# A change to a kernel

A Trainium2 kernel in Tile. Each change is traced through the code before it is run; then its result is given, and at the end why.

## The inputs

From the reference program:

~~~python
D_MODEL = 1024
BATCH = 1
SEQ = 2048
DEPTH = 1
CHUNK = 64
RET_HEADS = 4
RET_HEAD_DIM = D_MODEL // 8
RET_WIDTH = RET_HEADS * RET_HEAD_DIM
POOL_WINDOWS = (2, 4, 8, 16)
POOL_GROUPS = len(POOL_WINDOWS)
POOL_GROUP_DIM = D_MODEL // 8
POOL_WIDTH = POOL_GROUPS * POOL_GROUP_DIM
MIX_WIDTH = RET_WIDTH + POOL_WIDTH
IN_WIDTH = 4 * RET_WIDTH + POOL_WIDTH
D_FF = ((8 * D_MODEL // 3 + 127) // 128) * 128
CONV_WIDTH = 3
ROPE_BASE = 10000.0
LN_EPS = 1e-5
RMS_EPS = 1e-6
DEEPNORM_ALPHA = (2.0 * DEPTH) ** 0.25
DEEPNORM_BETA = (8.0 * DEPTH) ** -0.25
kernel_name = "hybrid_retention_pool_convffn_deepnorm"
_drawn_inputs = setup_inputs
def setup_inputs(seed: int = 0) -> dict:
    key = jax.random.key(seed)
    ks = jax.random.split(key, 20)
    f32 = jnp.float32
    L = DEPTH
    x = jax.random.normal(ks[0], (BATCH, SEQ, D_MODEL), f32)
    sd = D_MODEL ** -0.5
    w_qk = jax.random.normal(ks[1], (L, D_MODEL, 2 * RET_WIDTH), f32) * sd
    w_v = jax.random.normal(ks[2], (L, D_MODEL, RET_WIDTH), f32) * sd * DEEPNORM_BETA
    w_g = jax.random.normal(ks[3], (L, D_MODEL, RET_WIDTH), f32) * sd
    w_p = jax.random.normal(ks[4], (L, D_MODEL, POOL_WIDTH), f32) * sd * DEEPNORM_BETA
    w_in = jnp.concatenate([w_qk, w_v, w_g, w_p], axis=-1)
    w_pool = jax.random.normal(ks[5], (L, POOL_GROUPS, POOL_GROUP_DIM, POOL_GROUP_DIM), f32) * POOL_GROUP_DIM ** -0.5
    pool_scale = 1.0 + 0.1 * jax.random.normal(ks[6], (L, POOL_WIDTH), f32)
    w_out = jax.random.normal(ks[7], (L, MIX_WIDTH, D_MODEL), f32) * MIX_WIDTH ** -0.5 * DEEPNORM_BETA
    ln1_g = 1.0 + 0.05 * jax.random.normal(ks[8], (L, D_MODEL), f32)
    ln1_b = 0.02 * jax.random.normal(ks[9], (L, D_MODEL), f32)
    w_up = jax.random.normal(ks[10], (L, D_MODEL, 2 * D_FF), f32) * sd * DEEPNORM_BETA
    conv_w = jax.random.normal(ks[11], (L, CONV_WIDTH, D_FF), f32) * CONV_WIDTH ** -0.5
    conv_b = 0.02 * jax.random.normal(ks[12], (L, D_FF), f32)
    w_down = jax.random.normal(ks[13], (L, D_FF, D_MODEL), f32) * D_FF ** -0.5 * DEEPNORM_BETA
    ln2_g = 1.0 + 0.05 * jax.random.normal(ks[14], (L, D_MODEL), f32)
    ln2_b = 0.02 * jax.random.normal(ks[15], (L, D_MODEL), f32)
    return {"x": x, "w_in": w_in, "w_pool": w_pool, "pool_scale": pool_scale, "w_out": w_out,
            "ln1_g": ln1_g, "ln1_b": ln1_b, "w_up": w_up, "conv_w": conv_w, "conv_b": conv_b,
            "w_down": w_down, "ln2_g": ln2_g, "ln2_b": ln2_b}
def setup_inputs(seed=0):
    import zlib
    import numpy as np
    out = dict(_drawn_inputs(seed))
    spreads = {}
    factors = {'pool_scale': 3.073, 'ln1_b': 2.852, 'conv_b': 8.0, 'ln2_b': 2.869}
    for name, (base, spread) in spreads.items():
        noise = np.random.default_rng([zlib.crc32(name.encode()), seed]).standard_normal(out[name].shape)
        drawn = base * np.exp(spread * noise) if base else spread * noise
        out[name] = __import__('jax').numpy.asarray(drawn.astype(out[name].dtype))
    for name, factor in factors.items():
        out[name] = (out[name] * factor).astype(out[name].dtype)
    return out
~~~

## The kernel

This version passes the check below.

~~~python
import math
from contextlib import ExitStack
import numpy as np
import concourse.bass as bass
import concourse.tile as tile
from concourse import mybir
from concourse._compat import with_exitstack
from concourse.masks import make_identity
F32 = mybir.dt.float32
F32R = mybir.dt.float32r
AF = mybir.ActivationFunctionType
ALU = mybir.AluOpType
AX = mybir.AxisListType
P = 128
S = 2048
DM = 1024
H = 4
DFF = 2816
NF = DFF // P
KD = DM // P
TB = 512
NB = S // TB
NS = TB // P
L = 128
WINDOWS = (2, 4, 8, 16)
HALO = 16
LN_EPS = 1e-5
RMS_EPS = 1e-6
ALPHA = 2.0 ** 0.25
LOG_GAMMA = np.log(1.0 - 2.0 ** (-5.0 - np.arange(H, dtype=np.float32)))
GAMMA_L = [float(np.exp(np.float64(g) * L)) for g in LOG_GAMMA]
CHUNKS = ((0, 12), (12, 22))
@with_exitstack
def hybrid_block(ctx: ExitStack, tc: tile.TileContext, t: dict):
    nc = tc.nc
    const = ctx.enter_context(tc.tile_pool(name="const", bufs=1))
    big = ctx.enter_context(tc.tile_pool(name="big", bufs=1))
    wk = ctx.enter_context(tc.tile_pool(name="wk", bufs=2))
    mm = ctx.enter_context(tc.tile_pool(name="mm", bufs=4, space=bass.MemoryType.PSUM))
    dn = ctx.enter_context(tc.tile_pool(name="dn", bufs=4, space=bass.MemoryType.PSUM))
    def ps_mm():
        return mm.tile([P, 512], F32, name="ps")
    def ps_dn():
        return dn.tile([P, 512], F32, name="pd")
    def split(hi, lo, src):
        nc.scalar.copy(hi, src)
        nc.vector.tensor_tensor(lo, src, hi.bitcast(F32), ALU.subtract)
    def mm3(ps, l_hi, l_lo, r_hi, r_lo, start, stop):
        nc.tensor.matmul(ps, l_hi, r_hi, start=start, stop=False)
        nc.tensor.matmul(ps, l_hi, r_lo, start=False, stop=False)
        nc.tensor.matmul(ps, l_lo, r_hi, start=False, stop=stop)
    def weight(src):
        raw = big.tile([P, 1024], F32, name="raw", bufs=3)
        nc.sync.dma_start(raw, src)
        w = big.tile([P, 2, 1024], F32R, name="w", bufs=4)
        split(w[:, 0, :], w[:, 1, :], raw)
        return w
    ident = const.tile([P, P], F32, name="ident")
    make_identity(nc, ident)
    neg_half = const.tile([P, 4], F32, name="neg_half")
    nc.gpsimd.memset(neg_half, -0.5)
    state = const.tile([P, H, P], F32, name="state")
    p_halo = const.tile([P, 4, HALO], F32, name="p_halo")
    nc.gpsimd.memset(p_halo, 0.0)
    g_halo = const.tile([P, NF, 2], F32, name="g_halo")
    nc.gpsimd.memset(g_halo, 0.0)
    dmask = const.tile([P, H, P], F32, name="dmask")
    qdec = const.tile([P, H, P], F32, name="qdec")
    kdec = const.tile([P, H], F32, name="kdec")
    edge = const.tile([P, 4, HALO], F32, name="edge")
    pscale = const.tile([P, 4], F32, name="pscale")
    conv = const.tile([P, NF, 4], F32, name="conv")
    wpool = const.tile([P, 2, 4 * P], F32R, name="wpool")
    def load_consts():
        for dst, src in ((dmask, "dmask"), (qdec, "qdec"), (kdec, "kdec"), (edge, "edge"),
                         (pscale, "pool_scale"), (conv, "conv")):
            nc.scalar.dma_start(dst, t[src])
        raw = big.tile([P, 1024], F32, name="raw", bufs=3)
        nc.sync.dma_start(raw[:, :512], t["w_pool"])
        split(wpool[:, 0, :], wpool[:, 1, :], raw[:, :512])
    def row_stat_rstd(dst, var, n):
        nc.gpsimd.tensor_tensor(dst, var, neg_half[:, :n], ALU.pow)
    def load_x(b):
        xt = big.tile([P, 2, KD, TB], F32R, name="act")
        for k2 in range(KD // 2):
            raw = big.tile([P, 1024], F32, name="raw", bufs=3)
            nc.sync.dma_start(raw, t["xT"][b, :, 2 * k2:2 * k2 + 2, :])
            split(xt[:, 0, 2 * k2:2 * k2 + 2, :], xt[:, 1, 2 * k2:2 * k2 + 2, :],
                  raw.rearrange("p (k n) -> p k n", k=2))
        return xt
    def project(xt, w):
        ps = ps_mm()
        for k in range(KD):
            c = slice(k * P, (k + 1) * P)
            mm3(ps, w[:, 0, c], w[:, 1, c], xt[:, 0, k, :], xt[:, 1, k, :], k == 0, k == KD - 1)
        return ps
    def rope(ps, cos, sin, out):
        a = wk.tile([P, TB], F32, name="t1")
        nc.vector.tensor_tensor(a, ps, cos, ALU.mult)
        z = wk.tile([P, TB], F32, name="t2")
        nc.vector.tensor_tensor(z[64:128, :], ps[0:64, :], sin[0:64, :], ALU.mult)
        nc.vector.tensor_tensor(z[0:64, :], ps[64:128, :], sin[64:128, :], ALU.mult)
        nc.vector.tensor_tensor(out, a, z, ALU.add)
    def mixer(b, xt, mix):
        cos = big.tile([P, TB], F32, name="cos")
        nc.scalar.dma_start(cos, t["cos"][:, b * TB:(b + 1) * TB])
        sin = big.tile([P, TB], F32, name="sin")
        nc.scalar.dma_start(sin, t["sin"][:, b * TB:(b + 1) * TB])
        v = big.tile([P, NS, H * P], F32, name="v")
        wv = [weight(t["w_v"][i]) for i in range(4)]
        for s in range(NS):
            ps = ps_mm()
            for k in range(KD):
                c = slice((k % 2) * 512, (k % 2 + 1) * 512)
                w = wv[k // 2]
                tok = slice(s * P, (s + 1) * P)
                mm3(ps, xt[:, 0, k, tok], xt[:, 1, k, tok], w[:, 0, c], w[:, 1, c],
                    k == 0, k == KD - 1)
            nc.scalar.copy(v[:, s, :], ps)
        for h in range(H):
            q_t = wk.tile([P, TB], F32, name="t3")
            rope(project(xt, weight(t["w_q"][h])), cos, sin, q_t)
            k_t = wk.tile([P, TB], F32, name="t3")
            rope(project(xt, weight(t["w_k"][h])), cos, sin, k_t)
            retention(b, h, q_t, k_t, v, xt, mix)
            pooling(b, h, xt, mix)
    def retention(b, h, q_t, k_t, v, xt, mix):
        def blk(x):
            return x.rearrange("p (s i) -> p s i", s=NS)
        def over_blocks(x):
            return x.unsqueeze(1).broadcast_to([P, NS, P])
        hc = slice(h * P, (h + 1) * P)
        q_d = wk.tile([P, TB], F32, name="t4")
        nc.vector.tensor_tensor(blk(q_d), blk(q_t), over_blocks(qdec[:, h, :]), ALU.mult)
        ps_k = ps_dn()
        for s in range(NS):
            c = slice(s * P, (s + 1) * P)
            nc.tensor.transpose(ps_k[:, c], k_t[:, c], ident)
        k_d = wk.tile([P, TB], F32, name="t4")
        nc.scalar.activation(k_d, ps_k, AF.Copy, scale=kdec[:, h:h + 1])
        ps_s = ps_dn()
        for s in range(NS):
            c = slice(s * P, (s + 1) * P)
            nc.tensor.matmul(ps_s[:, c], k_t[:, c], q_t[:, c], start=True, stop=True)
        sc = wk.tile([P, TB], F32, name="t5", bufs=1)
        nc.vector.tensor_tensor(blk(sc), blk(ps_s), over_blocks(dmask[:, h, :]), ALU.mult)
        ps_kv = ps_dn()
        n_kv = NS if b < NB - 1 else NS - 1
        for s in range(n_kv):
            c = slice(s * P, (s + 1) * P)
            nc.tensor.matmul(ps_kv[:, c], k_d[:, c], v[:, s, hc], start=True, stop=True)
        mid = wk.tile([P, (NS - 1) * P], F32, name="t6", bufs=1)
        before = [state[:, h, :]] + [mid[:, s * P:(s + 1) * P] for s in range(NS - 1)]
        after = before[1:] + [state[:, h, :]]
        ps_o = ps_dn()
        for s in range(NS):
            c = slice(s * P, (s + 1) * P)
            first = b == 0 and s == 0
            nc.tensor.matmul(ps_o[:, c], sc[:, c], v[:, s, hc], start=True, stop=first)
            if not first:
                nc.tensor.matmul(ps_o[:, c], q_d[:, c], before[s], start=False, stop=True)
            if s < n_kv:
                if first:
                    nc.vector.tensor_copy(after[s], ps_kv[:, c])
                else:
                    nc.vector.scalar_tensor_tensor(after[s], before[s], GAMMA_L[h], ps_kv[:, c],
                                                   ALU.mult, ALU.add)
        sq = wk.tile([P, TB], F32, name="t7")
        nc.scalar.activation(sq, ps_o, AF.Square)
        ss = wk.tile([P, NS], F32, name="ss")
        nc.vector.tensor_reduce(ss, blk(sq), AX.X, ALU.add)
        nc.vector.tensor_scalar(ss, ss, 1.0 / P, RMS_EPS, ALU.mult, ALU.add)
        rstd = wk.tile([P, NS], F32, name="rstd")
        row_stat_rstd(rstd, ss, NS)
        rn = wk.tile([P, TB], F32, name="t7")
        nc.vector.tensor_tensor(blk(rn), blk(ps_o), rstd.unsqueeze(2).broadcast_to([P, NS, P]),
                                ALU.mult)
        ps_g = project(xt, weight(t["w_g"][h]))
        sg = wk.tile([P, TB], F32, name="t8")
        nc.scalar.activation(sg, ps_g, AF.Sigmoid)
        nc.vector.tensor_tensor(sg, sg, ps_g, ALU.mult)
        ps_t = ps_dn()
        for s in range(NS):
            c = slice(s * P, (s + 1) * P)
            nc.tensor.transpose(ps_t[:, c], rn[:, c], ident)
        m = wk.tile([P, TB], F32, name="t8")
        nc.vector.tensor_tensor(m, ps_t, sg, ALU.mult)
        mix[h] = big.tile([P, 2, TB], F32R, name="u", bufs=13)
        split(mix[h][:, 0, :], mix[h][:, 1, :], m)
    def pooling(b, g, xt, mix):
        w = WINDOWS[g]
        ps = project(xt, weight(t["w_p"][g]))
        n = HALO + TB
        pt = wk.tile([P, n], F32, name="t1")
        nc.scalar.copy(pt[:, HALO:], ps)
        nc.gpsimd.tensor_copy(pt[:, :HALO], p_halo[:, g, :])
        nc.gpsimd.tensor_copy(p_halo[:, g, :], pt[:, TB:])
        cur, half = pt, 1
        while half < w:
            nxt = wk.tile([P, n], F32, name="t2")
            lo = 2 * half - 1
            nc.gpsimd.tensor_tensor(nxt[:, lo:], cur[:, lo:], cur[:, lo - half:n - half], ALU.add)
            cur, half = nxt, 2 * half
        if b == 0:
            nc.vector.tensor_tensor(cur[:, HALO:2 * HALO], cur[:, HALO:2 * HALO], edge[:, g, :],
                                    ALU.mult)
        d = wk.tile([P, TB], F32, name="t8")
        nc.vector.scalar_tensor_tensor(d, cur[:, HALO:], 1.0 / w, pt[:, HALO:], ALU.mult,
                                       ALU.subtract)
        dd = big.tile([P, 2, TB], F32R, name="u", bufs=13)
        split(dd[:, 0, :], dd[:, 1, :], d)
        ps_y = ps_mm()
        c = slice(g * P, (g + 1) * P)
        mm3(ps_y, wpool[:, 0, c], wpool[:, 1, c], dd[:, 0, :], dd[:, 1, :], True, True)
        y = wk.tile([P, TB], F32, name="t8")
        nc.scalar.activation(y, ps_y, AF.Copy, scale=pscale[:, g:g + 1])
        mix[H + g] = big.tile([P, 2, TB], F32R, name="u", bufs=13)
        split(mix[H + g][:, 0, :], mix[H + g][:, 1, :], y)
    def load_gb(g, b):
        out = []
        for src in (g, b):
            r = big.tile([P, DM], F32, name="gb", bufs=2)
            nc.scalar.dma_start(r, t[src].partition_broadcast(P))
            out.append(r)
        return out
    def layernorm(y, gb):
        st = wk.tile([P, 2, 6], F32, name="st")
        for n in range(2):
            nc.vector.bn_stats(st[:, n, :], y[:, n * 512:(n + 1) * 512])
        mv = wk.tile([P, 2], F32, name="mv")
        nc.vector.bn_aggr(mv, st.rearrange("p a b -> p (a b)"))
        nc.vector.tensor_scalar_add(mv[:, 1:2], mv[:, 1:2], LN_EPS)
        rs = wk.tile([P, 1], F32, name="rs")
        row_stat_rstd(rs, mv[:, 1:2], 1)
        nc.vector.scalar_tensor_tensor(y, y, mv[:, 0:1], gb[0], ALU.subtract, ALU.mult)
        nc.vector.scalar_tensor_tensor(y, y, rs, gb[1], ALU.mult, ALU.add)
    def contract(acts, w_tiles, chunk, done):
        lo, hi = chunk
        for n in range(2):
            ws = [weight(w_tiles[n, i]) for i in range(lo // 2, hi // 2)]
            if n == 1 and (hi - lo) <= 8:
                order = [(f, s) for s in range(NS) for f in range(lo, hi)]
            else:
                order = [(f, s) for f in range(lo, hi) for s in range(NS)]
            pss = [ps_dn() for _ in range(NS)]
            for f, s in order:
                c = slice((f % 2) * 512, (f % 2 + 1) * 512)
                tok = slice(s * P, (s + 1) * P)
                a, w = acts[f], ws[(f - lo) // 2]
                mm3(pss[s], a[:, 0, tok], a[:, 1, tok], w[:, 0, c], w[:, 1, c],
                    f == lo, f == hi - 1)
                if f == hi - 1:
                    done(s, slice(n * 512, (n + 1) * 512), pss[s], n)
    def block(b):
        xt = load_x(b)
        if b == 0:
            load_consts()
        mix = {}
        mixer(b, xt, mix)
        ys = []
        for s in range(NS):
            y = big.tile([P, DM], F32, name="y", bufs=NS)
            r0 = b * TB + s * P
            nc.scalar.dma_start(y, t["x"][r0:r0 + P, :])
            ys.append(y)
        gb1 = load_gb("ln1_g", "ln1_b")
        x1 = None
        def mixed(s, cols, ps, n):
            nonlocal x1
            y = ys[s]
            nc.vector.scalar_tensor_tensor(y[:, cols], y[:, cols], ALPHA, ps, ALU.mult, ALU.add)
            if n == 0:
                return
            layernorm(y, gb1)
            if x1 is None:
                x1 = big.tile([P, 2, KD, TB], F32R, name="act")
            tok = slice(s * P, (s + 1) * P)
            for k4 in range(0, KD, 4):
                pt = ps_mm()
                for k in range(k4, k4 + 4):
                    nc.tensor.transpose(pt[:, (k - k4) * P:(k - k4 + 1) * P],
                                        y[:, k * P:(k + 1) * P], ident)
                split(x1[:, 0, k4:k4 + 4, tok], x1[:, 1, k4:k4 + 4, tok],
                      pt.rearrange("p (k i) -> p k i", k=4))
            nc.scalar.mul(y, y, ALPHA)
        contract(mix, t["w_out"], (0, KD), mixed)
        gb2 = load_gb("ln2_g", "ln2_b")
        def ffn_out(last):
            def done(s, cols, ps, n):
                y = ys[s]
                nc.vector.tensor_tensor(y[:, cols], y[:, cols], ps, ALU.add)
                if n == 1 and last:
                    layernorm(y, gb2)
                    r0 = b * TB + s * P
                    nc.gpsimd.dma_start(t["out"][r0:r0 + P, :], y)
            return done
        for chunk in CHUNKS:
            hs = {}
            for f in range(*chunk):
                hs[f] = up(b, f, x1)
            contract(hs, t["w_down"], chunk, ffn_out(chunk[1] == NF))
    def up(b, f, x1):
        wg = weight(t["w_gate"][f])
        wv = weight(t["w_val"][f])
        ps_g, ps_v = ps_mm(), ps_mm()
        pieces = (slice(0, 256), slice(256, 512)) if f == 0 else (slice(0, 512),)
        for sl in pieces:
            for ps, w in ((ps_g, wg), (ps_v, wv)):
                for k in range(KD):
                    c = slice(k * P, (k + 1) * P)
                    mm3(ps[:, sl], w[:, 0, c], w[:, 1, c], x1[:, 0, k, sl], x1[:, 1, k, sl],
                        k == 0, k == KD - 1)
        g = wk.tile([P, 2 + TB], F32, name="t1")
        nc.scalar.copy(g[:, 2:], ps_g)
        nc.gpsimd.tensor_copy(g[:, :2], g_halo[:, f, :])
        nc.gpsimd.tensor_copy(g_halo[:, f, :], g[:, TB:])
        z = wk.tile([P, TB], F32, name="t2")
        nc.scalar.activation(z, ps_g, AF.Identity, bias=conv[:, f, 3:4], scale=conv[:, f, 2:3])
        nc.vector.scalar_tensor_tensor(z, g[:, 1:1 + TB], conv[:, f, 1:2], z, ALU.mult, ALU.add)
        nc.vector.scalar_tensor_tensor(z, g[:, 0:TB], conv[:, f, 0:1], z, ALU.mult, ALU.add)
        sg = wk.tile([P, TB], F32, name="t3")
        nc.scalar.activation(sg, z, AF.Sigmoid)
        m = wk.tile([P, TB], F32, name="t4")
        nc.vector.tensor_tensor(m, z, ps_v, ALU.mult)
        nc.vector.tensor_tensor(m, m, sg, ALU.mult)
        u = big.tile([P, 2, TB], F32R, name="u", bufs=13)
        split(u[:, 0, :], u[:, 1, :], m)
        return u
    for b in range(NB):
        block(b)
def _tables():
    f32 = np.float32
    inv = (f32(10000.0) ** (-np.arange(0, P, 2, dtype=f32) / f32(P))).astype(f32)
    ang = np.arange(S, dtype=f32)[:, None] * inv[None, :]
    cos, sin = np.cos(ang).T, np.sin(ang).T
    lg = LOG_GAMMA.astype(np.float64)
    i = np.arange(L)
    scale = P ** -0.5
    seen = (i[:, None] // 64) <= (i[None, :] // 64)
    dist = np.abs(i[:, None] - i[None, :])
    dmask = np.stack([np.where(seen, scale * np.exp(g * dist), 0.0) for g in lg], axis=1)
    qdec = np.stack([np.exp(g * (i + 1.0)) for g in lg])
    kdec = np.stack([scale * np.exp(g * (L - 1.0 - i)) for g in lg], axis=1)
    pos = np.arange(1, HALO + 1)
    edge = np.stack([w / np.minimum(pos, w) for w in WINDOWS])
    return {
        "cos": np.concatenate([cos, cos]).astype(f32),
        "sin": np.concatenate([sin, -sin]).astype(f32),
        "dmask": dmask.astype(f32),
        "qdec": np.broadcast_to(qdec, (P, H, L)).astype(f32),
        "kdec": kdec.astype(f32),
        "edge": np.broadcast_to(edge, (P, 4, HALO)).astype(f32),
    }
def _layout(a):
    def stationary(w):
        return w.reshape(KD, P, -1, P).transpose(2, 1, 0, 3)
    def moving(w):
        return w.reshape(-1, 2, P, w.shape[1] // 512, 512).transpose(3, 0, 2, 1, 4)
    w_in = a["w_in"][0]
    q, k, v, g, p = (w_in[:, i * 512:(i + 1) * 512] for i in range(5))
    x = a["x"][0]
    conv = np.concatenate([a["conv_w"][0], a["conv_b"]], axis=0)
    return {
        "xT": x.reshape(NB, TB, KD, P).transpose(0, 3, 2, 1),
        "x": x,
        "w_q": stationary(q), "w_k": stationary(k), "w_g": stationary(g), "w_p": stationary(p),
        "w_v": moving(v)[0],
        "w_out": moving(a["w_out"][0]),
        "w_val": stationary(a["w_up"][0][:, :DFF]),
        "w_gate": stationary(a["w_up"][0][:, DFF:]),
        "w_down": moving(a["w_down"][0]),
        "w_pool": a["w_pool"][0].transpose(1, 0, 2),
        "pool_scale": a["pool_scale"][0].reshape(4, P).T,
        "conv": conv.reshape(4, NF, P).transpose(2, 1, 0),
        "ln1_g": a["ln1_g"][0], "ln1_b": a["ln1_b"][0],
        "ln2_g": a["ln2_g"][0], "ln2_b": a["ln2_b"][0],
    }
def kernel(**inputs):
    import concourse.bacc as bacc
    from concourse.bass_utils import run_bass_kernel_spmd
    arrays = _layout({k: np.asarray(v) for k, v in inputs.items()})
    arrays.update(_tables())
    nc = bacc.Bacc("TRN2", target_bir_lowering=False, num_devices=1)
    feeds, t = {}, {}
    for name, a in arrays.items():
        a = np.ascontiguousarray(a)
        feeds[f"in_{name}"] = a
        t[name] = nc.dram_tensor(f"in_{name}", a.shape, mybir.dt.from_np(a.dtype),
                                 kind="ExternalInput").ap()
    t["out"] = nc.dram_tensor("out_0", (S, DM), F32, kind="ExternalOutput").ap()
    with tile.TileContext(nc) as tc:
        hybrid_block(tc, t)
    r = run_bass_kernel_spmd(nc, [feeds], core_ids=[0])
    return r.results[0]["out_0"].reshape(1, S, DM)
~~~

## The check

Each version is built for the chip and then run in the instruction-level simulator with its race detector on. The run must end, and the outputs must be finite and agree with the reference within bounds. A version can fail by a data race, a semaphore race, a deadlock, NaN or inf, wrong values, a read of memory that it has not written, or a refusal by the build. The simulator fills memory that was never written with NaN and refuses most reads of bytes that still belong to an earlier tile. Tile gives a tile its slot at its first write; tiles of one tag take their slots in the order in which the code first writes them, while other ready work may be reordered; a deadlock over slots is found when the kernel is built. The race detector takes semaphore waits and drains, with what follows from them, as order. Queue order serves between TensorE's matmuls and transposes, except in the row-tile case below; on another engine it does not order a compute instruction's write after an earlier compute instruction's read, whatever the distance. It also counts as data races, when nothing orders them, two engines on one PSUM bank and 32-partition quadrant, reads included; two matmuls from different row tiles of one tiling mode into one bank and quadrant; and two Pool instructions in which different Q7 cores both read or both write the same 16 partitions, the cores being counted from each operand's start partition. A wait on an engine's compute instruction covers its earlier compute instructions. Most reads of SBUF or PSUM bytes last written under another tensor's name are refused, padding included.

## Change 1, to the kernel above

~~~diff
--- before.py
+++ after.py
@@ -29,7 +29,20 @@
 ALPHA = 2.0 ** 0.25
 LOG_GAMMA = np.log(1.0 - 2.0 ** (-5.0 - np.arange(H, dtype=np.float32)))
 GAMMA_L = [float(np.exp(np.float64(g) * L)) for g in LOG_GAMMA]
-CHUNKS = ((0, 12), (12, 22))
+CHUNKS = ((0, 8), (8, 16), (16, 22))
+W_BUFS, W_AHEAD = 6, 2
+U_BUFS = 9
+OUT_ORDER = (0, 1, 2, 4, 5, 6, 3, 7)
+MIXER = (
+    ("q", 0), ("k", 0), ("g", 0), ("scores", 0), ("p", 0), ("states", 0),
+    ("q", 1), ("outputs", 0), ("pooled", 0), ("k", 1), ("gated", 0),
+    ("g", 1), ("scores", 1), ("p", 1), ("states", 1),
+    ("q", 2), ("outputs", 1), ("pooled", 1), ("k", 2), ("gated", 1),
+    ("g", 2), ("scores", 2), ("q", 3), ("states", 2), ("k", 3), ("outputs", 2),
+    ("g", 3), ("gated", 2), ("scores", 3), ("p", 2), ("states", 3), ("p", 3),
+    ("outputs", 3), ("pooled", 2),
+)
+PROJ = tuple(("w_" + n, i) for n, i in MIXER if n in ("q", "k", "g", "p"))
 @with_exitstack
 def hybrid_block(ctx: ExitStack, tc: tile.TileContext, t: dict):
     nc = tc.nc
@@ -49,12 +62,29 @@
         nc.tensor.matmul(ps, l_hi, r_hi, start=start, stop=False)
         nc.tensor.matmul(ps, l_hi, r_lo, start=False, stop=False)
         nc.tensor.matmul(ps, l_lo, r_hi, start=False, stop=stop)
-    def weight(src):
+    w_order = []
+    for _ in range(NB):
+        w_order += [("w_v", i) for i in range(4)]
+        w_order += [(n, h) for n, h in PROJ]
+        w_order += [("w_out", n, i) for n in range(2) for i in range(KD // 2)]
+        for lo, hi in CHUNKS:
+            w_order += [(n, f) for f in range(lo, hi) for n in ("w_gate", "w_val")]
+            w_order += [("w_down", n, i) for n in range(2) for i in range(lo // 2, hi // 2)]
+    w_made, w_next = [], [0]
+    def make_weight():
+        name, *idx = w_order[len(w_made)]
         raw = big.tile([P, 1024], F32, name="raw", bufs=3)
-        nc.sync.dma_start(raw, src)
-        w = big.tile([P, 2, 1024], F32R, name="w", bufs=4)
+        nc.sync.dma_start(raw, t[name][tuple(idx)])
+        w = big.tile([P, 2, 1024], F32R, name="w", bufs=W_BUFS)
         split(w[:, 0, :], w[:, 1, :], raw)
-        return w
+        w_made.append(w)
+    def weight(*key):
+        i = w_next[0]
+        assert w_order[i] == key, (w_order[i], key)
+        w_next[0] += 1
+        while len(w_made) < min(i + 1 + W_AHEAD, len(w_order)):
+            make_weight()
+        return w_made[i]
     ident = const.tile([P, P], F32, name="ident")
     make_identity(nc, ident)
     neg_half = const.tile([P, 4], F32, name="neg_half")
@@ -80,14 +110,11 @@
         split(wpool[:, 0, :], wpool[:, 1, :], raw[:, :512])
     def row_stat_rstd(dst, var, n):
         nc.gpsimd.tensor_tensor(dst, var, neg_half[:, :n], ALU.pow)
-    def load_x(b):
-        xt = big.tile([P, 2, KD, TB], F32R, name="act")
-        for k2 in range(KD // 2):
-            raw = big.tile([P, 1024], F32, name="raw", bufs=3)
-            nc.sync.dma_start(raw, t["xT"][b, :, 2 * k2:2 * k2 + 2, :])
-            split(xt[:, 0, 2 * k2:2 * k2 + 2, :], xt[:, 1, 2 * k2:2 * k2 + 2, :],
-                  raw.rearrange("p (k n) -> p k n", k=2))
-        return xt
+    def load_x_piece(b, xt, k2):
+        raw = big.tile([P, 1024], F32, name="raw", bufs=3)
+        nc.sync.dma_start(raw, t["xT"][b, :, 2 * k2:2 * k2 + 2, :])
+        split(xt[:, 0, 2 * k2:2 * k2 + 2, :], xt[:, 1, 2 * k2:2 * k2 + 2, :],
+              raw.rearrange("p (k n) -> p k n", k=2))
     def project(xt, w):
         ps = ps_mm()
         for k in range(KD):
@@ -101,121 +128,138 @@
         nc.vector.tensor_tensor(z[64:128, :], ps[0:64, :], sin[0:64, :], ALU.mult)
         nc.vector.tensor_tensor(z[0:64, :], ps[64:128, :], sin[64:128, :], ALU.mult)
         nc.vector.tensor_tensor(out, a, z, ALU.add)
-    def mixer(b, xt, mix):
-        cos = big.tile([P, TB], F32, name="cos")
-        nc.scalar.dma_start(cos, t["cos"][:, b * TB:(b + 1) * TB])
-        sin = big.tile([P, TB], F32, name="sin")
-        nc.scalar.dma_start(sin, t["sin"][:, b * TB:(b + 1) * TB])
+    def values(b):
+        xt = big.tile([P, 2, KD, TB], F32R, name="act")
         v = big.tile([P, NS, H * P], F32, name="v")
-        wv = [weight(t["w_v"][i]) for i in range(4)]
+        pss = [ps_dn() for _ in range(NS)]
+        for k in range(KD):
+            if k % 2 == 0:
+                load_x_piece(b, xt, k // 2)
+                w = weight("w_v", k // 2)
+            c = slice((k % 2) * 512, (k % 2 + 1) * 512)
+            for s in range(NS):
+                tok = slice(s * P, (s + 1) * P)
+                mm3(pss[s], xt[:, 0, k, tok], xt[:, 1, k, tok], w[:, 0, c], w[:, 1, c],
+                    k == 0, k == KD - 1)
         for s in range(NS):
-            ps = ps_mm()
-            for k in range(KD):
-                c = slice((k % 2) * 512, (k % 2 + 1) * 512)
-                w = wv[k // 2]
-                tok = slice(s * P, (s + 1) * P)
-                mm3(ps, xt[:, 0, k, tok], xt[:, 1, k, tok], w[:, 0, c], w[:, 1, c],
-                    k == 0, k == KD - 1)
-            nc.scalar.copy(v[:, s, :], ps)
-        for h in range(H):
-            q_t = wk.tile([P, TB], F32, name="t3")
-            rope(project(xt, weight(t["w_q"][h])), cos, sin, q_t)
-            k_t = wk.tile([P, TB], F32, name="t3")
-            rope(project(xt, weight(t["w_k"][h])), cos, sin, k_t)
-            retention(b, h, q_t, k_t, v, xt, mix)
-            pooling(b, h, xt, mix)
-    def retention(b, h, q_t, k_t, v, xt, mix):
+            nc.scalar.copy(v[:, s, :], pss[s])
+        return xt, v
+    def mixer(b, xt, v, mix):
+        cs = big.tile([P, 2, TB], F32, name="gb", bufs=2)
+        nc.scalar.dma_start(cs, t["cos_sin"][:, :, b * TB:(b + 1) * TB])
+        cos, sin = cs[:, 0, :], cs[:, 1, :]
+        r = [{} for _ in range(H)]
+        n_kv = NS if b < NB - 1 else NS - 1
         def blk(x):
             return x.rearrange("p (s i) -> p s i", s=NS)
         def over_blocks(x):
             return x.unsqueeze(1).broadcast_to([P, NS, P])
-        hc = slice(h * P, (h + 1) * P)
-        q_d = wk.tile([P, TB], F32, name="t4")
-        nc.vector.tensor_tensor(blk(q_d), blk(q_t), over_blocks(qdec[:, h, :]), ALU.mult)
-        ps_k = ps_dn()
-        for s in range(NS):
-            c = slice(s * P, (s + 1) * P)
-            nc.tensor.transpose(ps_k[:, c], k_t[:, c], ident)
-        k_d = wk.tile([P, TB], F32, name="t4")
-        nc.scalar.activation(k_d, ps_k, AF.Copy, scale=kdec[:, h:h + 1])
-        ps_s = ps_dn()
-        for s in range(NS):
-            c = slice(s * P, (s + 1) * P)
-            nc.tensor.matmul(ps_s[:, c], k_t[:, c], q_t[:, c], start=True, stop=True)
-        sc = wk.tile([P, TB], F32, name="t5", bufs=1)
-        nc.vector.tensor_tensor(blk(sc), blk(ps_s), over_blocks(dmask[:, h, :]), ALU.mult)
-        ps_kv = ps_dn()
-        n_kv = NS if b < NB - 1 else NS - 1
-        for s in range(n_kv):
-            c = slice(s * P, (s + 1) * P)
-            nc.tensor.matmul(ps_kv[:, c], k_d[:, c], v[:, s, hc], start=True, stop=True)
-        mid = wk.tile([P, (NS - 1) * P], F32, name="t6", bufs=1)
-        before = [state[:, h, :]] + [mid[:, s * P:(s + 1) * P] for s in range(NS - 1)]
-        after = before[1:] + [state[:, h, :]]
-        ps_o = ps_dn()
-        for s in range(NS):
-            c = slice(s * P, (s + 1) * P)
-            first = b == 0 and s == 0
-            nc.tensor.matmul(ps_o[:, c], sc[:, c], v[:, s, hc], start=True, stop=first)
-            if not first:
-                nc.tensor.matmul(ps_o[:, c], q_d[:, c], before[s], start=False, stop=True)
-            if s < n_kv:
-                if first:
-                    nc.vector.tensor_copy(after[s], ps_kv[:, c])
+        def cols(s):
+            return slice(s * P, (s + 1) * P)
+        def q(h):
+            r[h]["q"] = wk.tile([P, TB], F32, name="t3")
+            rope(project(xt, weight("w_q", h)), cos, sin, r[h]["q"])
+            q_d = r[h]["qd"] = wk.tile([P, TB], F32, name="t4")
+            nc.vector.tensor_tensor(blk(q_d), blk(r[h]["q"]), over_blocks(qdec[:, h, :]),
+                                    ALU.mult)
+        def k(h):
+            r[h]["k"] = wk.tile([P, TB], F32, name="t3")
+            rope(project(xt, weight("w_k", h)), cos, sin, r[h]["k"])
+        def gate(h):
+            ps = project(xt, weight("w_g", h))
+            sg = r[h]["sg"] = wk.tile([P, TB], F32, name="t8")
+            nc.scalar.activation(sg, ps, AF.Sigmoid)
+            nc.vector.tensor_tensor(sg, sg, ps, ALU.mult)
+        def scores(h):
+            q_t, k_t = r[h]["q"], r[h]["k"]
+            ps_k, ps_s = ps_dn(), ps_dn()
+            for s in range(NS):
+                nc.tensor.transpose(ps_k[:, cols(s)], k_t[:, cols(s)], ident)
+            for s in range(NS):
+                nc.tensor.matmul(ps_s[:, cols(s)], k_t[:, cols(s)], q_t[:, cols(s)],
+                                 start=True, stop=True)
+            k_d = r[h]["kd"] = wk.tile([P, TB], F32, name="t9", bufs=1)
+            nc.scalar.activation(k_d, ps_k, AF.Copy, scale=kdec[:, h:h + 1])
+            sc = r[h]["sc"] = wk.tile([P, TB], F32, name="t5", bufs=1)
+            nc.vector.tensor_tensor(blk(sc), blk(ps_s), over_blocks(dmask[:, h, :]), ALU.mult)
+        def states(h):
+            hc = slice(h * P, (h + 1) * P)
+            ps = ps_dn()
+            for s in range(n_kv):
+                nc.tensor.matmul(ps[:, cols(s)], r[h]["kd"][:, cols(s)], v[:, s, hc],
+                                 start=True, stop=True)
+            old = wk.tile([P, P * NS], F32, name="t6", bufs=1)
+            nc.gpsimd.tensor_copy(old[:, 0:P], state[:, h, :])
+            before = [old[:, cols(s)] for s in range(NS)]
+            after = before[1:] + [state[:, h, :]]
+            for s in range(n_kv):
+                if b == 0 and s == 0:
+                    nc.vector.tensor_copy(after[s], ps[:, cols(s)])
                 else:
-                    nc.vector.scalar_tensor_tensor(after[s], before[s], GAMMA_L[h], ps_kv[:, c],
-                                                   ALU.mult, ALU.add)
-        sq = wk.tile([P, TB], F32, name="t7")
-        nc.scalar.activation(sq, ps_o, AF.Square)
-        ss = wk.tile([P, NS], F32, name="ss")
-        nc.vector.tensor_reduce(ss, blk(sq), AX.X, ALU.add)
-        nc.vector.tensor_scalar(ss, ss, 1.0 / P, RMS_EPS, ALU.mult, ALU.add)
-        rstd = wk.tile([P, NS], F32, name="rstd")
-        row_stat_rstd(rstd, ss, NS)
-        rn = wk.tile([P, TB], F32, name="t7")
-        nc.vector.tensor_tensor(blk(rn), blk(ps_o), rstd.unsqueeze(2).broadcast_to([P, NS, P]),
-                                ALU.mult)
-        ps_g = project(xt, weight(t["w_g"][h]))
-        sg = wk.tile([P, TB], F32, name="t8")
-        nc.scalar.activation(sg, ps_g, AF.Sigmoid)
-        nc.vector.tensor_tensor(sg, sg, ps_g, ALU.mult)
-        ps_t = ps_dn()
-        for s in range(NS):
-            c = slice(s * P, (s + 1) * P)
-            nc.tensor.transpose(ps_t[:, c], rn[:, c], ident)
-        m = wk.tile([P, TB], F32, name="t8")
-        nc.vector.tensor_tensor(m, ps_t, sg, ALU.mult)
-        mix[h] = big.tile([P, 2, TB], F32R, name="u", bufs=13)
-        split(mix[h][:, 0, :], mix[h][:, 1, :], m)
-    def pooling(b, g, xt, mix):
-        w = WINDOWS[g]
-        ps = project(xt, weight(t["w_p"][g]))
-        n = HALO + TB
-        pt = wk.tile([P, n], F32, name="t1")
-        nc.scalar.copy(pt[:, HALO:], ps)
-        nc.gpsimd.tensor_copy(pt[:, :HALO], p_halo[:, g, :])
-        nc.gpsimd.tensor_copy(p_halo[:, g, :], pt[:, TB:])
-        cur, half = pt, 1
-        while half < w:
-            nxt = wk.tile([P, n], F32, name="t2")
-            lo = 2 * half - 1
-            nc.gpsimd.tensor_tensor(nxt[:, lo:], cur[:, lo:], cur[:, lo - half:n - half], ALU.add)
-            cur, half = nxt, 2 * half
-        if b == 0:
-            nc.vector.tensor_tensor(cur[:, HALO:2 * HALO], cur[:, HALO:2 * HALO], edge[:, g, :],
-                                    ALU.mult)
-        d = wk.tile([P, TB], F32, name="t8")
-        nc.vector.scalar_tensor_tensor(d, cur[:, HALO:], 1.0 / w, pt[:, HALO:], ALU.mult,
-                                       ALU.subtract)
-        dd = big.tile([P, 2, TB], F32R, name="u", bufs=13)
-        split(dd[:, 0, :], dd[:, 1, :], d)
-        ps_y = ps_mm()
-        c = slice(g * P, (g + 1) * P)
-        mm3(ps_y, wpool[:, 0, c], wpool[:, 1, c], dd[:, 0, :], dd[:, 1, :], True, True)
-        y = wk.tile([P, TB], F32, name="t8")
-        nc.scalar.activation(y, ps_y, AF.Copy, scale=pscale[:, g:g + 1])
-        mix[H + g] = big.tile([P, 2, TB], F32R, name="u", bufs=13)
-        split(mix[H + g][:, 0, :], mix[H + g][:, 1, :], y)
+                    nc.vector.scalar_tensor_tensor(after[s], before[s], GAMMA_L[h],
+                                                   ps[:, cols(s)], ALU.mult, ALU.add)
+            r[h]["before"] = before
+        def outputs(h):
+            hc = slice(h * P, (h + 1) * P)
+            ps_o = ps_dn()
+            for s in range(NS):
+                first = b == 0 and s == 0
+                nc.tensor.matmul(ps_o[:, cols(s)], r[h]["sc"][:, cols(s)], v[:, s, hc],
+                                 start=True, stop=first)
+                if not first:
+                    nc.tensor.matmul(ps_o[:, cols(s)], r[h]["qd"][:, cols(s)],
+                                     r[h]["before"][s], start=False, stop=True)
+            sq = wk.tile([P, TB], F32, name="t7")
+            nc.scalar.activation(sq, ps_o, AF.Square)
+            ss = wk.tile([P, NS], F32, name="ss")
+            nc.vector.tensor_reduce(ss, blk(sq), AX.X, ALU.add)
+            nc.vector.tensor_scalar(ss, ss, 1.0 / P, RMS_EPS, ALU.mult, ALU.add)
+            rstd = wk.tile([P, NS], F32, name="rstd")
+            row_stat_rstd(rstd, ss, NS)
+            rn = r[h]["rn"] = wk.tile([P, TB], F32, name="t7")
+            nc.vector.tensor_tensor(blk(rn), blk(ps_o),
+                                    rstd.unsqueeze(2).broadcast_to([P, NS, P]), ALU.mult)
+        def gated(h):
+            ps = ps_dn()
+            for s in range(NS):
+                nc.tensor.transpose(ps[:, cols(s)], r[h]["rn"][:, cols(s)], ident)
+            m = wk.tile([P, TB], F32, name="t10")
+            nc.vector.tensor_tensor(m, ps, r[h]["sg"], ALU.mult)
+            mix[h] = big.tile([P, 2, TB], F32R, name="u", bufs=U_BUFS)
+            split(mix[h][:, 0, :], mix[h][:, 1, :], m)
+        def pool(g):
+            w = WINDOWS[g]
+            ps = project(xt, weight("w_p", g))
+            n = HALO + TB
+            pt = wk.tile([P, n], F32, name="t1")
+            nc.scalar.copy(pt[:, HALO:], ps)
+            nc.gpsimd.tensor_copy(pt[:, :HALO], p_halo[:, g, :])
+            nc.gpsimd.tensor_copy(p_halo[:, g, :], pt[:, TB:])
+            cur, half = pt, 1
+            while half < w:
+                nxt = wk.tile([P, n], F32, name="t2")
+                lo = 2 * half - 1
+                nc.gpsimd.tensor_tensor(nxt[:, lo:], cur[:, lo:], cur[:, lo - half:n - half],
+                                        ALU.add)
+                cur, half = nxt, 2 * half
+            if b == 0:
+                nc.vector.tensor_tensor(cur[:, HALO:2 * HALO], cur[:, HALO:2 * HALO],
+                                        edge[:, g, :], ALU.mult)
+            d = wk.tile([P, TB], F32, name="t10")
+            nc.vector.scalar_tensor_tensor(d, cur[:, HALO:], 1.0 / w, pt[:, HALO:], ALU.mult,
+                                           ALU.subtract)
+            dd = r[g]["dd"] = big.tile([P, 2, TB], F32R, name="u", bufs=U_BUFS)
+            split(dd[:, 0, :], dd[:, 1, :], d)
+        def pooled(g):
+            ps, dd = ps_dn(), r[g]["dd"]
+            c = cols(g)
+            mm3(ps, wpool[:, 0, c], wpool[:, 1, c], dd[:, 0, :], dd[:, 1, :], True, True)
+            y = wk.tile([P, TB], F32, name="t10")
+            nc.scalar.activation(y, ps, AF.Copy, scale=pscale[:, g:g + 1])
+            mix[H + g] = big.tile([P, 2, TB], F32R, name="u", bufs=U_BUFS)
+            split(mix[H + g][:, 0, :], mix[H + g][:, 1, :], y)
+        return dict(q=q, k=k, g=gate, p=pool, scores=scores, states=states, outputs=outputs,
+                    gated=gated, pooled=pooled)
     def load_gb(g, b):
         out = []
         for src in (g, b):
@@ -223,10 +267,9 @@
             nc.scalar.dma_start(r, t[src].partition_broadcast(P))
             out.append(r)
         return out
-    def layernorm(y, gb):
-        st = wk.tile([P, 2, 6], F32, name="st")
-        for n in range(2):
-            nc.vector.bn_stats(st[:, n, :], y[:, n * 512:(n + 1) * 512])
+    def stats(st, y, n):
+        nc.vector.bn_stats(st[:, n, :], y[:, n * 512:(n + 1) * 512])
+    def layernorm(st, y, gb):
         mv = wk.tile([P, 2], F32, name="mv")
         nc.vector.bn_aggr(mv, st.rearrange("p a b -> p (a b)"))
         nc.vector.tensor_scalar_add(mv[:, 1:2], mv[:, 1:2], LN_EPS)
@@ -234,82 +277,115 @@
         row_stat_rstd(rs, mv[:, 1:2], 1)
         nc.vector.scalar_tensor_tensor(y, y, mv[:, 0:1], gb[0], ALU.subtract, ALU.mult)
         nc.vector.scalar_tensor_tensor(y, y, rs, gb[1], ALU.mult, ALU.add)
-    def contract(acts, w_tiles, chunk, done):
-        lo, hi = chunk
+    def contract(acts, order, w_name, by_token, done, between):
+        n_f = len(order)
         for n in range(2):
-            ws = [weight(w_tiles[n, i]) for i in range(lo // 2, hi // 2)]
-            if n == 1 and (hi - lo) <= 8:
-                order = [(f, s) for s in range(NS) for f in range(lo, hi)]
+            ws = []
+            pss = [ps_dn() for _ in range(NS)]
+            def step(j, s):
+                if len(ws) <= j // 2:
+                    ws.append(weight(*w_name(n, j // 2)))
+                c = slice((j % 2) * 512, (j % 2 + 1) * 512)
+                tok = slice(s * P, (s + 1) * P)
+                a, w = acts[order[j]], ws[j // 2]
+                mm3(pss[s], a[:, 0, tok], a[:, 1, tok], w[:, 0, c], w[:, 1, c],
+                    j == 0, j == n_f - 1)
+                if j == n_f - 1:
+                    done(n, s, slice(n * 512, (n + 1) * 512), pss[s])
+            if n == 1 and by_token:
+                for s in range(NS):
+                    for j in range(n_f):
+                        step(j, s)
+                    between(n, s)
             else:
-                order = [(f, s) for f in range(lo, hi) for s in range(NS)]
-            pss = [ps_dn() for _ in range(NS)]
-            for f, s in order:
-                c = slice((f % 2) * 512, (f % 2 + 1) * 512)
-                tok = slice(s * P, (s + 1) * P)
-                a, w = acts[f], ws[(f - lo) // 2]
-                mm3(pss[s], a[:, 0, tok], a[:, 1, tok], w[:, 0, c], w[:, 1, c],
-                    f == lo, f == hi - 1)
-                if f == hi - 1:
-                    done(s, slice(n * 512, (n + 1) * 512), pss[s], n)
+                for j in range(n_f):
+                    for s in range(NS):
+                        step(j, s)
+                    between(n, j)
     def block(b):
-        xt = load_x(b)
+        xt, v = values(b)
         if b == 0:
             load_consts()
         mix = {}
-        mixer(b, xt, mix)
-        ys = []
+        steps = mixer(b, xt, v, mix)
+        for name, i in MIXER:
+            steps[name](i)
+        ys, sts = [], []
         for s in range(NS):
             y = big.tile([P, DM], F32, name="y", bufs=NS)
             r0 = b * TB + s * P
             nc.scalar.dma_start(y, t["x"][r0:r0 + P, :])
             ys.append(y)
-        gb1 = load_gb("ln1_g", "ln1_b")
-        x1 = None
-        def mixed(s, cols, ps, n):
-            nonlocal x1
+            sts.append(wk.tile([P, 2, 6], F32, name="st", bufs=2 * NS))
+        gb = load_gb("ln1_g", "ln1_b")
+        x1 = []
+        def mixed(n, s, c, ps):
             y = ys[s]
-            nc.vector.scalar_tensor_tensor(y[:, cols], y[:, cols], ALPHA, ps, ALU.mult, ALU.add)
-            if n == 0:
-                return
-            layernorm(y, gb1)
-            if x1 is None:
-                x1 = big.tile([P, 2, KD, TB], F32R, name="act")
+            nc.vector.scalar_tensor_tensor(y[:, c], y[:, c], ALPHA, ps, ALU.mult, ALU.add)
+            stats(sts[s], y, n)
+            if n == 1:
+                layernorm(sts[s], y, gb)
+        def turn(s):
+            y = ys[s]
+            if not x1:
+                x1.append(big.tile([P, 2, KD, TB], F32R, name="act"))
             tok = slice(s * P, (s + 1) * P)
             for k4 in range(0, KD, 4):
-                pt = ps_mm()
+                pt = ps_dn()
                 for k in range(k4, k4 + 4):
                     nc.tensor.transpose(pt[:, (k - k4) * P:(k - k4 + 1) * P],
                                         y[:, k * P:(k + 1) * P], ident)
-                split(x1[:, 0, k4:k4 + 4, tok], x1[:, 1, k4:k4 + 4, tok],
+                split(x1[0][:, 0, k4:k4 + 4, tok], x1[0][:, 1, k4:k4 + 4, tok],
                       pt.rearrange("p (k i) -> p k i", k=4))
             nc.scalar.mul(y, y, ALPHA)
-        contract(mix, t["w_out"], (0, KD), mixed)
-        gb2 = load_gb("ln2_g", "ln2_b")
-        def ffn_out(last):
-            def done(s, cols, ps, n):
+        def between(n, i):
+            if n == 0 and i == 3:
+                steps["gated"](H - 1)
+                steps["pooled"](3)
+            if n == 1 and i >= 2:
+                turn(i - 2)
+        contract(mix, OUT_ORDER, lambda n, i: ("w_out", n, i), True, mixed, between)
+        hs, parts = {}, {}
+        for f in range(2):
+            parts[f] = gates(f)
+        for f in range(2):
+            up(f, parts[f], x1[0], slice(0, 256))
+        turn(2)
+        turn(3)
+        for f in range(2):
+            up(f, parts[f], x1[0], slice(256, 512))
+            hs[f] = act(f, parts[f])
+        gb = load_gb("ln2_g", "ln2_b")
+        sts = [wk.tile([P, 2, 6], F32, name="st", bufs=2 * NS) for _ in range(NS)]
+        for chunk in CHUNKS:
+            last = chunk[1] == NF
+            for f in range(*chunk):
+                if f >= 2:
+                    part = gates(f)
+                    up(f, part, x1[0], slice(0, 512))
+                    hs[f] = act(f, part)
+            def done(n, s, c, ps):
                 y = ys[s]
-                nc.vector.tensor_tensor(y[:, cols], y[:, cols], ps, ALU.add)
-                if n == 1 and last:
-                    layernorm(y, gb2)
-                    r0 = b * TB + s * P
-                    nc.gpsimd.dma_start(t["out"][r0:r0 + P, :], y)
-            return done
-        for chunk in CHUNKS:
-            hs = {}
-            for f in range(*chunk):
-                hs[f] = up(b, f, x1)
-            contract(hs, t["w_down"], chunk, ffn_out(chunk[1] == NF))
-    def up(b, f, x1):
-        wg = weight(t["w_gate"][f])
-        wv = weight(t["w_val"][f])
-        ps_g, ps_v = ps_mm(), ps_mm()
-        pieces = (slice(0, 256), slice(256, 512)) if f == 0 else (slice(0, 512),)
-        for sl in pieces:
-            for ps, w in ((ps_g, wg), (ps_v, wv)):
-                for k in range(KD):
-                    c = slice(k * P, (k + 1) * P)
-                    mm3(ps[:, sl], w[:, 0, c], w[:, 1, c], x1[:, 0, k, sl], x1[:, 1, k, sl],
-                        k == 0, k == KD - 1)
+                nc.vector.tensor_tensor(y[:, c], y[:, c], ps, ALU.add)
+                if last:
+                    stats(sts[s], y, n)
+                    if n == 1:
+                        layernorm(sts[s], y, gb)
+                        r0 = b * TB + s * P
+                        nc.gpsimd.dma_start(t["out"][r0:r0 + P, :], y)
+            contract(hs, list(range(*chunk)), lambda n, i: ("w_down", n, chunk[0] // 2 + i),
+                     last, done, lambda n, i: None)
+    def gates(f):
+        return weight("w_gate", f), weight("w_val", f), ps_mm(), ps_mm()
+    def up(f, part, x1, sl):
+        wg, wv, ps_g, ps_v = part
+        for ps, w in ((ps_g, wg), (ps_v, wv)):
+            for k in range(KD):
+                c = slice(k * P, (k + 1) * P)
+                mm3(ps[:, sl], w[:, 0, c], w[:, 1, c], x1[:, 0, k, sl], x1[:, 1, k, sl],
+                    k == 0, k == KD - 1)
+    def act(f, part):
+        ps_g, ps_v = part[2:]
         g = wk.tile([P, 2 + TB], F32, name="t1")
         nc.scalar.copy(g[:, 2:], ps_g)
         nc.gpsimd.tensor_copy(g[:, :2], g_halo[:, f, :])
@@ -323,7 +399,7 @@
         m = wk.tile([P, TB], F32, name="t4")
         nc.vector.tensor_tensor(m, z, ps_v, ALU.mult)
         nc.vector.tensor_tensor(m, m, sg, ALU.mult)
-        u = big.tile([P, 2, TB], F32R, name="u", bufs=13)
+        u = big.tile([P, 2, TB], F32R, name="u", bufs=U_BUFS)
         split(u[:, 0, :], u[:, 1, :], m)
         return u
     for b in range(NB):
@@ -344,8 +420,8 @@
     pos = np.arange(1, HALO + 1)
     edge = np.stack([w / np.minimum(pos, w) for w in WINDOWS])
     return {
-        "cos": np.concatenate([cos, cos]).astype(f32),
-        "sin": np.concatenate([sin, -sin]).astype(f32),
+        "cos_sin": np.stack([np.concatenate([cos, cos]), np.concatenate([sin, -sin])],
+                            axis=1).astype(f32),
         "dmask": dmask.astype(f32),
         "qdec": np.broadcast_to(qdec, (P, H, L)).astype(f32),
         "kdec": kdec.astype(f32),
@@ -365,7 +441,7 @@
         "x": x,
         "w_q": stationary(q), "w_k": stationary(k), "w_g": stationary(g), "w_p": stationary(p),
         "w_v": moving(v)[0],
-        "w_out": moving(a["w_out"][0]),
+        "w_out": moving(a["w_out"][0].reshape(KD, P, DM)[list(OUT_ORDER)].reshape(DM, DM)),
         "w_val": stationary(a["w_up"][0][:, :DFF]),
         "w_gate": stationary(a["w_up"][0][:, DFF:]),
         "w_down": moving(a["w_down"][0]),
~~~

### Trace

1. Hunks in order.
- Constants: three `CHUNKS`, `W_BUFS` 6, `W_AHEAD` 2, `U_BUFS` 9, the step list `MIXER`, `PROJ`.
- `weight`: becomes a prefetcher over `w_order`; tags `raw` (3 slots), `w` (6).
- `load_x_piece`, `values`: x pieces interleaved with `w_v`; four `pd` banks.
- `mixer`: split into steps; `cs` on tag `gb`; new tags `t9` (1 slot), `t10` (2); `t6` grows to 512 columns with a new GpSimd copy from `state`; `u` has 9 slots.
- `stats`/`layernorm`: `st` passed in, 8 slots.
- `contract`, `block`: `between`, `turn` on `pd`, `gates`/`up`/`act`.
- `_tables`, `_layout`: `cos_sin`, row blocks of `w_out` permuted by `OUT_ORDER`.

2. Does the assert in `weight` hold? Calls per block: `w_v` 0..3; the q, k, g, p steps in `MIXER` order, which is `PROJ`; `("w_out", n, i)` for n 0..1, i 0..3; `gates(0)`, `gates(1)`, then f 2..7; `w_down` with `chunk[0] // 2 + i`. Chunk (8,16) gives 4..7, chunk (16,22) has `n_f` 6 and gives 8..10. `w_order` lists `range(lo // 2, hi // 2)`, the same numbers. The keys match throughout.

3. SBUF per partition, in bytes.
- `big`: raw 3×4096 = 12288; w 6×8192 = 49152; act 32768; v 8192; gb 8192; u 9×4096 = 36864; y 16384. Sum 163840. The passing version: 12288+32768+32768+2048+2048+8192+53248+16384+8192 = 167936.
- `wk` grows by t9 2048, t10 4096, t6 512, and st from 2 to 8 small slots.
- Net growth is about 3 KiB. Is the limit close?
- `wk` now: t1 2×2112, t2 2×2112, t3, t4, t7, t8, t10 4096 each, t5, t6, t9 2048 each: 8448+20480+6144 = 35072. Small tags, 16 slots, about 1024 at 64 each.
- `const`: 512+16+2048+256+176+2048+2048+16+256+16+352+4096 = 11840.
- Total about 211776 against roughly 208 KiB = 212992. It fits with about 1.2 KiB spare; the exact padding rule is not printed, so a refusal for space cannot be wholly excluded.

4. Slots of `u` (9) in the mixer, in write order: dd0, mix4, mix0, dd1, mix5, mix1, mix2, dd2, dd3, mix6, then mix3, mix7 inside `between(0, 3)`.
- dd0 is freed by the `mm3` in `pooled(0)`, dd1 by `pooled(1)`.
- At mix6: mix4, mix0, mix5, mix1, mix2, dd2, dd3 hold 7, mix6 is the 8th; dd2 then frees.
- mix3 makes 8 (with dd3), mix7 makes 9. No tenth is needed.
- In the FFN a chunk holds at most 8, and all mix tiles were read in `contract` before. Enough slots.

5. Slots of `w` (6). In the by-token pass four `w_out` tiles stay live until s = 3, and by the end of the call for the fourth two more have been made: 6. At `gates(1)`: gate0, val0, gate1, val1 live, plus gate2, val2 prefetched: 6, taking slots that the finished `contract` matmuls release. The last `w_down` by-token pass holds 3 plus 2. The count never passes 6.

6. The small `wk` tags.
- t3: q0, k0, then q1 after `scores(0)` has read both.
- t4: qd0, qd1, then qd2 at `("q", 2)`, after `outputs(0)`. qd3 at `("q", 3)` needs qd1's slot, freed by `outputs(1)`, earlier in the list.
- t5 (1 slot): sc3 follows `outputs(2)`; sc1 follows `outputs(0)`.
- t9: kd3 follows `states(2)`. t6: `old` of head 3 follows `outputs(2)`.
- t8: sg3 at `("g", 3)` while sg2 is live, sg1 freed by `gated(1)`: 2.
- gb: `cs` frees after the last rope; `gb1` takes two slots afterwards.
Every reader precedes the next writer in program order, so no cycle comes from these.

7. `pd` (4 banks) in `contract` for `w_out`, n = 0. `pss[0..3]` are first written at j = 0 and stay live until `done` at j = 7. At j = 3, `between` runs `steps["gated"](H - 1)`, whose first line is `ps = ps_dn()`, then `nc.tensor.transpose(ps[:, cols(s)], ...)`. Is there a fifth slot?
- `dn` has `bufs=4`, and all tiles carry the name `pd`.
- The fifth tile needs one of `pss` released. `pss[s]` is released after `mixed` reads it, after j = 7.
- j = 6 reads `acts[OUT_ORDER[6]]` = `mix[3]`, written by `split` from `m`, which is `nc.vector.tensor_tensor(m, ps, r[h]["sg"], ...)` on the fifth tile.
- The four `pss` are written before it in code order, so they take the slots first. Earlier `pd` tiles do not matter: once all are freed, four go to `pss`.
- Cycle: the transpose waits on a slot, the slot on j = 7, j = 6 on `mix[3]`, `mix[3]` on the transpose. `pooled(3)` has the same cycle through `mix[7]`. This is a slot deadlock on every schedule, found at build.

8. `pd` at n = 1: `turn(0)` runs after s = 2, when pss0 has been read by `mixed`, so its two tiles get slots, and pss3 gets one after. This part has no cycle.

9. `states`: `nc.gpsimd.tensor_copy(old[:, 0:P], state[:, h, :])` runs for b = 0 too. Who wrote `state`? There is no memset of it; the first write is `after[3]` later in the same function. At b = 0, h = 0 the copy reads unwritten memory. The copied NaN is unused, since the condition `b == 0 and s == 0` skips both readers of `before[0]`, but the read itself counts as a failure of the unwritten-read kind. It would be met only in a run, after the build.

10. `up` in halves: `start=True` on columns 256..511 clears the bank's written-bits but keeps the data, as the Trainium skill's "PSUM — Partial Sum Buffer" states, and the first half's group is complete by then. Columns 0..255 of `x1` come from `turn(0)`, `turn(1)`. The four `ps` banks hold parts 0 and 1 exactly. Values are intact.

11. Layout: pair i, half j%2 of the permuted `w_out` is row block `OUT_ORDER[j]`, matching `acts[order[j]]`. `cs` is [128, 2, 512] against `cos_sin[:, :, slice]`, equal shapes. `gb` is rebound after `mixed` has finished being traced. `bn_stats` for half n follows the residual add on that half.

12. Weighing. The slot cycle of step 7 is certain and arises while the kernel is scheduled, ahead of any simulation. The unwritten read of `state` in step 9 ranks second and would not be reached. The tight SBUF total of step 3 is a lesser risk. The forecast is a deadlock over `pd` slots reported by the build.

Verdict before the run: it deadlocks (chance of passing: 2 in 100).

### Result

The version deadlocked.

~~~text
DeadlockException: Deadlock detected!
Tile y_4961 (needed by I-4962, InstDMACopy from kernel.py::317) is waiting for a slot of tag 'y' (without tag= or offset=, a tile's tag is its name) of pool 'big' (bufs=4); all of that tag's slots are held by y_1094, y_1097, y_1100, y_1103.
Tile gb_1722 (needed by I-1723, InstDMACopy from kernel.py::267) is waiting for a slot of tag 'gb' (without tag= or offset=, a tile's tag is its name) of pool 'big' (bufs=2); all of that tag's slots are held by gb_1106, gb_1108.
Tile t6_4503 (needed by I-4504, InstTensorCopy from kernel.py::192) is waiting for a slot of tag 't6' (without tag= or offset=, a tile's tag is its name) of pool 'wk' (bufs=1); all of that tag's slots are held by t6_4289.
Tile pd_1172 (needed by I-1173, InstMatmult from kernel.py::225) is waiting for a slot of tag 'pd' (without tag= or offset=, a tile's tag is its name) of pool 'dn' (bufs=4); all of that tag's slots are held by pd_1110, pd_1111, pd_1112, pd_1113.
Tile w_1296 (needed by I-1297, InstTensorCopy from kernel.py::59) is waiting for a slot of tag 'w' (without tag= or offset=, a tile's tag is its name) of pool 'big' (bufs=6); all of that tag's slots are held by w_1145, w_1193, w_1222, w_1263, w_1274, w_1285.
Tile raw_1456 (needed by I-1457, InstDMACopy from kernel.py::77) is waiting for a slot of tag 'raw' (without tag= or offset=, a tile's tag is its name) of pool 'big' (bufs=3); all of that tag's slots are held by raw_1294, raw_1444, raw_1449.
If the tiles on a line above must be live at the same time, raise bufs= for their tag or give some of them another tag.
  line 467, in kernel: with tile.TileContext(nc) as tc:
~~~

## Trying a fix

Step 7 of the trace found this fault: `pd_1172`, needed by I-1173, is the tile of `gated(H - 1)`, and `pd_1110` to `pd_1113` are the four `pss`. A repair must take `gated` and `pooled` off `pd`; step 9's unwritten read of `state` is mended too.

~~~diff
--- before.py
+++ after.py
@@ -190,5 +190,6 @@
                                  start=True, stop=True)
             old = wk.tile([P, P * NS], F32, name="t6", bufs=1)
-            nc.gpsimd.tensor_copy(old[:, 0:P], state[:, h, :])
+            if b > 0:
+                nc.gpsimd.tensor_copy(old[:, 0:P], state[:, h, :])
             before = [old[:, cols(s)] for s in range(NS)]
             after = before[1:] + [state[:, h, :]]
@@ -221,5 +222,5 @@
                                     rstd.unsqueeze(2).broadcast_to([P, NS, P]), ALU.mult)
         def gated(h):
-            ps = ps_dn()
+            ps = ps_mm()
             for s in range(NS):
                 nc.tensor.transpose(ps[:, cols(s)], r[h]["rn"][:, cols(s)], ident)
@@ -252,5 +253,5 @@
             split(dd[:, 0, :], dd[:, 1, :], d)
         def pooled(g):
-            ps, dd = ps_dn(), r[g]["dd"]
+            ps, dd = ps_mm(), r[g]["dd"]
             c = cols(g)
             mm3(ps, wpool[:, 0, c], wpool[:, 1, c], dd[:, 0, :], dd[:, 1, :], True, True)
~~~

The `ps` tag has four banks, and every projection tile is read within its own step, so `gated` and `pooled` find a slot while `pss` stays open. `gates` takes all four only after `contract`, when these tiles are freed. PSUM stays at eight banks. In block 0 nobody reads `old[:, 0:P]`, so the guard leaves no unwritten read. The other tags were recounted without a cycle. What remains is the narrow SBUF total and a race that only the run would show. Chance of passing: 88 in 100.

The patched version passed the check.

The run confirms that the patches together build and pass; it was not run on a chip. The patch cures the slot fault. The guard was not tested alone. "A repair must take `gated` and `pooled` off `pd`" is too strict: only the two calls that `between` makes meet the full tag, and making those two before `contract` would break the cycle as well. The patch moves the calls for the other heads and groups too, so they now share four `ps` slots with the projections.

## Why change 1 failed

The rule is the one that the build's message applies: a tag has only its `bufs` slots, and a tile holds its slot until its last reader or writer has run. Before the change, `mixer` wrote every `mix` tile ahead of the four banks of `contract`, so no open accumulator waited on a later tile of its own tag.

The copy from `state` at b = 0 breaks another rule, that memory must be written before it is read. No run showed that failure.

On a chip. The build stops while the instructions are being ordered, so no program exists and nothing reaches a chip.

The trace in hindsight. Step 7 decided it, by the right cause.

The total of 211776 bytes in step 3 recounts correctly, but it rested on a guessed 64 bytes per small slot and an unprinted padding rule. The patched version changes no SBUF tag or slot count and builds, so space was no fault. Its pass also supports the slot counts of steps 4, 5 and 6, the `turn` tiles on `pd` in step 8 and the half-bank argument of step 10, in the simulator only. Step 9's unwritten read was not reached in the failing run, and the patched version guards that copy.

To carry over. When a change moves a producer into the middle of an accumulation loop, count the PSUM tiles of its tag that are live at that point against `bufs`. If the open accumulators fill the tag and depend on the moved producer's result, the build deadlocks.
